# A change to a kernel

A Trainium2 kernel in Tile. Each change is traced through the code before it is run; then its result is given, and at the end why.

## The inputs

From the reference program:

~~~python
D_MODEL = 2048
BATCH = 1
SEQ = 256
DEPTH = 1
CHUNK = 128
SGU_GROUPS = 8
SGU_GROUP_DIM = D_MODEL // 16
SGU_WIDTH = SGU_GROUPS * SGU_GROUP_DIM
FOX_HEADS = 8
HEAD_DIM = 128
FOX_WIDTH = FOX_HEADS * HEAD_DIM
Q_BLOCK = 128
N_GROUPS = 4
EXPERTS_PER_GROUP = 8
N_EXPERTS = N_GROUPS * EXPERTS_PER_GROUP
TOP_K = 2
D_EXPERT = D_MODEL // 4
EXPERT_BLOCK = 128
EPS = 1e-6
OFF_U = 0
OFF_V = OFF_U + SGU_WIDTH
OFF_Q = OFF_V + SGU_WIDTH
OFF_K = OFF_Q + FOX_WIDTH
OFF_VA = OFF_K + FOX_WIDTH
OFF_F = OFF_VA + FOX_WIDTH
OFF_GATE = OFF_F + FOX_HEADS
IN_COLS = OFF_GATE + 2 * D_MODEL
kernel_name = 'hybrid_sgu_fox_hmoe_block'
_drawn_inputs = setup_inputs
def setup_inputs(seed: int = 0) -> dict:
    key = jax.random.key(seed)
    ks = jax.random.split(key, 24)
    f32 = jnp.float32
    nrm = lambda k, shape, s: jax.random.normal(k, shape, f32) * s
    L = DEPTH
    return {
        'x': jax.random.normal(ks[0], (BATCH, SEQ, D_MODEL), f32),
        'norm1_g': 1.0 + nrm(ks[1], (L, D_MODEL), 0.05),
        'w_in': nrm(ks[2], (L, D_MODEL, IN_COLS), D_MODEL ** -0.5),
        'b_gate': nrm(ks[3], (L, 2 * D_MODEL), 0.1),
        'b_forget': 2.0 + nrm(ks[4], (L, FOX_HEADS), 0.5),
        'sgu_ln_g': 1.0 + nrm(ks[5], (L, SGU_WIDTH), 0.05),
        'sgu_ln_b': nrm(ks[6], (L, SGU_WIDTH), 0.05),
        'w_spatial': nrm(ks[7], (L, SGU_GROUPS, CHUNK, CHUNK), CHUNK ** -0.5),
        'b_spatial': 1.0 + nrm(ks[8], (L, SGU_GROUPS, CHUNK), 0.1),
        'q_norm_g': 1.0 + nrm(ks[9], (L, HEAD_DIM), 0.05),
        'k_norm_g': 1.0 + nrm(ks[10], (L, HEAD_DIM), 0.05),
        'w_proj_sgu': nrm(ks[11], (L, SGU_WIDTH, D_MODEL), SGU_WIDTH ** -0.5),
        'w_proj_fox': nrm(ks[12], (L, FOX_WIDTH, D_MODEL), FOX_WIDTH ** -0.5),
        'w_out': nrm(ks[13], (L, D_MODEL, D_MODEL), D_MODEL ** -0.5),
        'norm2_g': 1.0 + nrm(ks[14], (L, D_MODEL), 0.05),
        'w_router_group': nrm(ks[15], (L, D_MODEL, N_GROUPS), D_MODEL ** -0.5),
        'b_router_group': nrm(ks[16], (L, N_GROUPS), 0.01),
        'w_router_expert': nrm(ks[17], (L, D_MODEL, N_EXPERTS), D_MODEL ** -0.5),
        'b_router_expert': nrm(ks[18], (L, N_EXPERTS), 0.01),
        'w_expert_gate': nrm(ks[19], (L, N_EXPERTS, D_MODEL, D_EXPERT), D_MODEL ** -0.5),
        'w_expert_up': nrm(ks[20], (L, N_EXPERTS, D_MODEL, D_EXPERT), D_MODEL ** -0.5),
        'w_expert_down': nrm(ks[21], (L, N_EXPERTS, D_EXPERT, D_MODEL), D_EXPERT ** -0.5),
    }
def setup_inputs(seed=0):
    import zlib
    import numpy as np
    out = dict(_drawn_inputs(seed))
    spreads = {}
    factors = {'sgu_ln_b': 3.322, 'b_router_group': 5.253, 'b_router_expert': 3.875, 'k_norm_g': 2.794}
    for name, (base, spread) in spreads.items():
        noise = np.random.default_rng([zlib.crc32(name.encode()), seed]).standard_normal(out[name].shape)
        drawn = base * np.exp(spread * noise) if base else spread * noise
        out[name] = __import__('jax').numpy.asarray(drawn.astype(out[name].dtype))
    for name, factor in factors.items():
        out[name] = (out[name] * factor).astype(out[name].dtype)
    return out
~~~

## The kernel

This version passes the check below. Parts that the changes do not touch are left out, as marked.

~~~python
from collections import deque
from contextlib import ExitStack
import concourse.bass as bass
import concourse.tile as tile
from concourse import mybir
from concourse._compat import with_exitstack
from concourse.masks import make_identity
F32 = mybir.dt.float32
F32R = mybir.dt.float32r
BF16 = mybir.dt.bfloat16
I32 = mybir.dt.int32
AF = mybir.ActivationFunctionType
ALU = mybir.AluOpType
AX = mybir.AxisListType
P = 128
S = 256
D = 2048
NT = 2
KT = 16
SW = 1024
NH = 8
NG = 4
EPG = 8
# ... lines 24 to 33 stand in the diff
@with_exitstack
def hybrid_block(ctx: ExitStack, tc: tile.TileContext, a, out, dbg=None):
# ... lines 36 to 47 stand in the diff
    bsT = ctile([P, NH], F32, "bsT")
    bfr = ctile([P, NH], F32, "bfr")
    ident = ctile([P, P], F32, "ident")
    identb = ctile([P, P], BF16, "identb")
    onesb = ctile([P, P], BF16, "onesb")
    triu = ctile([P, P], F32, "triu")
    striub = ctile([P, P], BF16, "striub")
    onstril = ctile([P, 2, P], F32, "onstril")
    negtri = ctile([P, P], BF16, "negtri")
    mhalf = ctile([P, NH], F32, "mhalf")
    eps_t = ctile([P, 1], F32, "eps_t")
    rstd = ctile([P, NT], F32, "rstd")
    rstd2 = ctile([P, NT], F32, "rstd2")
# ... lines 61 to 68 stand in the diff
        t = small.tile([P, NH], F32, tag="rsq", name="rsq")[:, :n]
        nc.vector.tensor_tensor(t, v, y, ALU.mult)
# ... lines 71 to 77 stand in the diff
    fr = front.enter_context(tc.tile_pool(name="ring", bufs=2))
    sp = front.enter_context(tc.tile_pool(name="split", bufs=4))
    tp = front.enter_context(tc.tile_pool(name="ftmp", bufs=1))
    zp = front.enter_context(tc.tile_pool(name="zps", bufs=4, space=PSUM))
    trp = front.enter_context(tc.tile_pool(name="trps", bufs=2, space=PSUM))
    scp = front.enter_context(tc.tile_pool(name="scps", bufs=2, space=PSUM))
    hT = [hp.tile([P, KT, S], F32R, tag=f"hT{i}", name=f"hT{i}") for i in range(2)]
    sT = [hp.tile([P, NH, S], F32R, tag=f"sT{i}", name=f"sT{i}") for i in range(2)]
    oT = [hp.tile([P, NH, S], F32R, tag=f"oT{i}", name=f"oT{i}") for i in range(2)]
    used = {"ring": 0, "split": 0}
    wide = [True]
    def ring():
        used["ring"] += 1
        pool = ex if wide[0] and used["ring"] % 3 == 0 else fr
        return pool.tile([P, 8, 512], F32, tag="w", name="w")
    def split_tiles():
        used["split"] += 1
        pool, bufs = (ex, 2 // PER) if wide[0] and used["split"] % (6 // PER) >= 4 // PER else (sp, 4 // PER)
        return [pool.tile([P, PER * 512], F32R, tag=t, name=t, bufs=bufs) for t in ("wh", "wl")]
    warm = small.tile([P, 1], F32, tag="warm", name="warm", bufs=1)
    nc.vector.memset(warm, 0.0)
    nc.scalar.activation(warm, warm, AF.Copy)
    nc.scalar.dma_start(g1T, a["g1T"])
    xt = ring().rearrange("p a b -> p (a b)").rearrange("p (k t) -> p k t", k=KT)
    w0 = ring()
    cuts = [0, 2, 4, 8, 16]
    steps = [slice(i, j) for i, j in zip(cuts, cuts[1:])]
    for sl in steps:
        nc.sync.dma_start(xt[:, sl], a["xT"][:, sl])
        if sl.stop <= 8:
            nc.sync.dma_start(w0[:, sl], a["w_in"][0][:, sl])
    nc.gpsimd.memset(mhalf, -0.5)
    nc.gpsimd.memset(eps_t, EPS)
    make_identity(nc, ident)
    nc.gpsimd.memset(onesb, 1.0)
    nc.gpsimd.memset(onstril, 1.0)
    def affine(o, i, op, cm, pat, fill):
        nc.gpsimd.affine_select(out=o, in_=i, compare_op=op, fill=fill, base=0,
                                pattern=[[pat, P]], channel_multiplier=cm)
    affine(triu, onstril[:, 0], ALU.is_ge, -1, 1, 0.0)
    affine(onstril[:, 1], onstril[:, 1], ALU.is_gt, 1, -1, 0.0)
    affine(striub, onesb, ALU.is_gt, -1, 1, 0.0)
    nc.gpsimd.memset(negtri, 0.0)
    affine(negtri, negtri, ALU.is_ge, 1, -1, NEG)
    nc.gpsimd.tensor_copy(identb, ident)
    ii = small.tile([P, CAP], I32, tag="ii", name="ii", bufs=1)
    nc.gpsimd.iota(ii, pattern=[[1, CAP]], base=1, channel_multiplier=0)
    nc.gpsimd.tensor_copy(iota1, ii)
    nc.vector.tensor_tensor(low, iota1[:, 0:EPG].unsqueeze(1).to_broadcast([P, EPG, EPG]),
                            iota1[:, 0:EPG].unsqueeze(2).to_broadcast([P, EPG, EPG]), ALU.is_lt)
    nc.vector.tensor_scalar(desc, iota1[:, 0:EPG], -1.0, float(EPG + 1), ALU.mult, ALU.add)
    for kt in range(KT):
        nc.scalar.activation(hT[0][:, kt], xt[:, kt], AF.Copy, scale=g1T[:, kt:kt + 1])
        nc.vector.scalar_tensor_tensor(hT[1][:, kt], xt[:, kt], g1T[:, kt:kt + 1], hT[0][:, kt].bitcast(F32),
                                       ALU.mult, ALU.subtract)
    side = deque()
    def tick(n):
        while n > 0 and side:
            try:
                next(side[0])
# ... lines 138 to 140 left out
    def flush():
        while side:
            tick(1)
    def product(halves, lhs, first=None, width=512, rate=1, hook=None):
        z = [zp.tile([P, 512], F32, tag="z", name="z")[:, :width] for _ in range(NT)]
# ... lines 146 to 148 left out
        for src, kt0 in halves:
            if first is None or c:
                w = ring()[:, :, :width]
                cut = 4 if first is not None else 8
                for i in range(0, 8, cut):
                    nc.sync.dma_start(w[:, i:i + cut], src[:, i:i + cut])
            else:
                w = first
            for j in range(0, 8, per):
                wv = w[:, j:j + per]
                wh, wl = (t.rearrange("p (a b) -> p a b", a=per) for t in split_tiles())
                nc.scalar.activation(wh, wv, AF.Copy)
                nc.vector.tensor_tensor(wl, wv, wh.bitcast(F32), ALU.subtract)
                for i in range(per):
                    kt = kt0 + j + i
                    for tb in range(NT):
                        hi = lhs[0][:, kt, tb * P:(tb + 1) * P]
                        lo = lhs[1][:, kt, tb * P:(tb + 1) * P]
# ... lines 167 to 170 left out
                    if hook is not None:
# ... lines 172 to 174 left out
    def z_chunk(c, first=None, rate=1, hook=None):
        src = a["w_in"][c]
        return product([(src[:, 0:8], 0), (src[:, 8:16], 8)], hT, first, rate=rate, hook=hook)
    def tr_tile():
        return trp.tile([P, 4, P], F32, tag="tr", name="ps")
    def zt_tile():
        return tp.tile([P, 512], F32, tag="zt", name="zt", bufs=4)
    def evac_act(zz, dst, func, c0):
        for tb in range(NT):
            nc.scalar.activation(dst[:, tb, c0:c0 + 512], zz[tb], func, scale=rstd[:, tb:tb + 1])
            yield
    def split_out(dst, idx, ps):
        nc.scalar.activation(dst[0][idx], ps, AF.Copy)
        nc.vector.tensor_tensor(dst[1][idx], ps, dst[0][idx].bitcast(F32), ALU.subtract)
    T = ExitStack()
    tpool = T.enter_context(tc.tile_pool(name="tpool", bufs=1))
# ... lines 191 to 194 left out
    nc.sync.dma_start(x1, a["x"])
    lng = tpool.tile([P, 2, SW], F32, tag="t3", name="lng")
    wf = ex.tile([P, 512], F32, tag="bg", name="wf", bufs=2)[:, :KT * NH].rearrange("p (a b) -> p a b", a=KT)
# ... lines 198 to 205 left out
    def first_side():
        for tb in range(NT):
            nc.scalar.activation(v_sb.rearrange("p a b -> p (a b)"), x1[:, tb], AF.Square, accum_out=ss[:, tb, 0:1])
            yield
        sv = small.tile([P, NT], F32, tag="sv", name="sv")
# ... lines 211 to 215 left out
        for tb in range(NT):
# ... lines 217 to 235 left out
    def sgu_side(z3):
        yield from evac_act(z3, u_sb, AF.Gelu_apprx_tanh, 512)
        for g in range(NH):
            sl = slice(g * P, (g + 1) * P)
            s_ps = scp.tile([P, 512], F32, tag="sc", name="s_ps")[:, :S].rearrange("p (a b) -> p a b", a=NT)
# ... lines 241 to 243 left out
        for tb in range(NT):
# ... lines 245 to 254 left out
        fq_ps = scp.tile([P, 512], F32, tag="sc", name="fq_ps")[:, :S]
# ... lines 256 to 265 left out
        f_ps = scp.tile([P, 512], F32, tag="sc", name="f_ps")
        for tb in range(NT):
# ... lines 268 to 271 left out
        for tb in range(NT):
# ... lines 273 to 282 left out
    def qk_side(zz, which, c, dst):
        for tb in range(NT):
# ... lines 285 to 306 left out
            else:
                nc.vector.tensor_scalar(d, ps, qkg[:, 1:2], None, ALU.mult)
            yield
    def attention_side(qT, kT, va):
        for h in range(NH):
            dr = tpool.tile([P, 3, P], F32, tag="dr", name="dr", bufs=1)
            nc.vector.tensor_scalar(dr[:, 0], onstril[:, 1], lf[:, 0, h:h + 1], None, ALU.mult)
            nc.vector.tensor_scalar(dr[:, 1:3], onstril, lf[:, 1, h:h + 1], None, ALU.mult)
            sc = scp.tile([P, 512], F32, tag="sc", name="sc")
            b0, b1 = sc[:, 0:P], sc[:, P:3 * P]
            nc.tensor.matmul(b0, qT[:, h, 0:P], kT[:, h, 0:P], start=True, stop=False)
            nc.tensor.matmul(b0, triu, dr[:, 0], start=False, stop=False)
            nc.tensor.matmul(b0, identb, negtri, start=False, stop=True)
            nc.tensor.matmul(b1, qT[:, h, P:S], kT[:, h], start=True, stop=False)
            nc.tensor.matmul(b1, triu, dr[:, 1:3].rearrange("p a b -> p (a b)"), start=False, stop=False)
            nc.tensor.matmul(sc[:, P:2 * P], onstril[:, 0], dr[:, 0], start=False, stop=False)
            nc.tensor.matmul(sc[:, 2 * P:3 * P], identb, negtri, start=False, stop=True)
            yield
            mx = small.tile([P, 2], F32, tag="mx", name="mx")
# ... lines 326 to 328 left out
            yield
            pr = tpool.tile([P, 3 * P], F32, tag="pr", name="pr", bufs=2)
            sm = small.tile([P, 2], F32, tag="sm", name="sm")
            nc.scalar.activation(pr[:, 0:P], b0, AF.Exp, bias=mx[:, 0:1], accum_out=sm[:, 0:1])
            nc.scalar.activation(pr[:, P:3 * P], b1, AF.Exp, bias=mx[:, 1:2], accum_out=sm[:, 1:2])
            yield
# ... lines 335 to 337 left out
            yield
            ps = tr_tile()
            for i in range(3):
                nc.tensor.transpose(ps[:, i], pr[:, i * P:(i + 1) * P], ident)
            pT = tpool.tile([P, 3 * P], F32, tag="pT", name="pT", bufs=2)
            nc.vector.tensor_copy(pT, ps[:, 0:3].rearrange("p a b -> p (a b)"))
            yield
            ops = trp.tile([P, 512], F32, tag="tr", name="ops")[:, :S]
            hc = slice(h * P, (h + 1) * P)
            nc.tensor.matmul(ops, va[:, 0, hc], pT[:, 0:S], start=True, stop=False)
            nc.tensor.matmul(ops[:, P:S], va[:, 1, hc], pT[:, S:3 * P], start=False, stop=True)
            split_out(oT, (slice(None), h), ops)
            yield
    side.append(first_side())
    z2 = z_chunk(2, hook=load_ln)
    flush()
    side.append(evac_act(z2, u_sb, AF.Gelu_apprx_tanh, 0))
    z3 = z_chunk(3)
    load_small([(ws, "wsT"), (bsT, "bsT"), (wf, "wf"), (bfr, "b_forget"), (qkg, "qkg")])
    nc.gpsimd.affine_select(out=ws, in_=ws, compare_op=ALU.is_ge, fill=0.0, base=0,
                            pattern=[[0, NH], [1, P]], channel_multiplier=-1)
    flush()
    side.append(sgu_side(z3))
    side.append(forget_side())
    zz = z_chunk(4, rate=2)
    flush()
    qT = tpool.tile([P, NH, S], F32, tag="t1", name="qT")
    kT = tpool.tile([P, NH, S], F32, tag="t2", name="kT")
    va = tpool.tile([P, NT, SW], F32, tag="t3", name="va")
    for i in range(4):
        side.append(qk_side(zz, i // 2, i % 2, (qT, kT)[i // 2]))
        zz = z_chunk(5 + i)
        flush()
    side.append(evac_act(zz, va, AF.Copy, 0))
    zz = z_chunk(9)
    flush()
    load_small([(g2T, "g2T"), (wr, "wr"), (br, "br"), (g2p, "g2p")])
    side.append(evac_act(zz, va, AF.Copy, 512))
    side.append(attention_side(qT, kT, va))
    def gate_side(zz, w, n, t):
        bg = ex.tile([P, 512], F32, tag="bg", name="bg", bufs=2)
        c0 = w * D + n * 512
        nc.scalar.dma_start(bg, a["b_gate"][c0:c0 + 512].partition_broadcast(P))
        for tb in range(NT):
            nc.vector.scalar_tensor_tensor(t[tb], zz[tb], rstd[:, tb:tb + 1], bg, ALU.mult, ALU.add)
            yield
            nc.scalar.activation(t[tb], t[tb], AF.Tanh, scale=0.5)
            yield
    def y_side(y, t):
        for tb in range(NT):
            nc.vector.scalar_tensor_tensor(t[tb], t[tb], 1.0, y[tb], ALU.add, ALU.mult)
            yield
    def m_side(y2, t, n):
        for tb in range(NT):
            nc.vector.scalar_tensor_tensor(t[2 + tb], t[2 + tb], 1.0, y2[tb], ALU.add, ALU.mult)
            yield
            m = ex.tile([P, NT, 512], F32, tag="m", name="m")[:, tb]
            nc.vector.tensor_tensor(m, t[tb], t[2 + tb], ALU.add)
            yield
            ps = tr_tile()
            for i in range(4):
                nc.tensor.transpose(ps[:, i], m[:, i * P:(i + 1) * P], ident)
            ix = (slice(None), slice(4 * n, 4 * n + 4), slice(tb * P, (tb + 1) * P))
            nc.scalar.activation(mT[0][ix], ps, AF.Copy, scale=0.5)
            nc.vector.scalar_tensor_tensor(mT[1][ix], ps, 0.5, mT[0][ix].bitcast(F32), ALU.mult, ALU.subtract)
            yield
    mT = None
    for n in range(4):
        zs = z_chunk(10 + 2 * n, rate=1 if n else 2)
        if mT is None:
            z_first = zs
            zs = None
        else:
            flush()
            t = [zt_tile() for _ in range(4)]
            side.append(gate_side(zs, 0, n, t[0:2]))
        zf = z_chunk(11 + 2 * n, rate=1 if n else 2)
        flush()
        if mT is None:
            T.close()
            mp = front.enter_context(tc.tile_pool(name="mp", bufs=1))
            mT = [mp.tile([P, KT, S], F32R, tag=f"mT{i}", name=f"mT{i}") for i in range(2)]
            t = [zt_tile() for _ in range(4)]
            side.append(gate_side(z_first, 0, n, t[0:2]))
        side.append(gate_side(zf, 1, n, t[2:4]))
        src = a["w_proj"][n]
        y1 = product([(src[:, 0:8], 0)], sT, rate=2)
        flush()
        side.append(y_side(y1, t[0:2]))
        y2 = product([(src[:, 8:16], 0)], oT)
        flush()
        side.append(m_side(y2, t, n))
# ... lines 430 to 454 stand in the diff
        k0 = c0 // P
        for tb in range(NT):
            xs = x1[:, tb, c0:c0 + width]
            nc.vector.tensor_tensor(xs, xs, zz[tb], ALU.add)
            yield
            sq = zt_tile()[:, :width]
            nc.scalar.activation(sq, xs, AF.Square, accum_out=ss[:, tb, b:b + 1])
            ps = tr_tile()[:, :nk]
            for i in range(nk):
                nc.tensor.transpose(ps[:, i], xs[:, i * P:(i + 1) * P], ident)
            yield
            xT = zt_tile().rearrange("p (a b) -> p a b", a=4)[:, :nk]
            nc.vector.tensor_tensor(xT, ps, g2T[:, k0:k0 + nk].unsqueeze(2).to_broadcast([P, nk, P]), ALU.mult)
            yield
            for i in range(nk):
# ... lines 470 to 476 stand in the diff
        src = a["w_out"][n][:, :, o:o + width]
        def hook(c):
            if b == 0 and c == 12:
                flush()
                hps.close()
# ... lines 482 to 491 stand in the diff
    s2 = small.tile([P, NT], F32, tag="s2", name="s2")
# ... lines 493 to 499 stand in the diff
    if dbg is not None:
        nc.sync.dma_start(dbg[:, 0:2 * D], x1.rearrange("p a b -> p (a b)"))
        nc.sync.dma_start(dbg[:, 2 * D:2 * D + 72], lg.rearrange("p a b -> p (a b)"))
    pools[1] = ctx.enter_context(tc.tile_pool(name="rb", bufs=1))
    mo = ctx.enter_context(tc.tile_pool(name="moe", bufs=1))
    gup = ctx.enter_context(tc.tile_pool(name="gup", bufs=2, space=PSUM))
    trm = ctx.enter_context(tc.tile_pool(name="trm", bufs=1, space=PSUM))
# ... lines 507 to 515 stand in the diff
            for _ in range(n):
                nc.tensor.matmul(ps, onesb, onesb, start=True, stop=True)
    def rt(shape, name, dt=F32):
        return mo.tile(shape, dt, tag=name, name=name)
    def over(t, n):
        return t.unsqueeze(2).to_broadcast([P, t.shape[1], n])
    tt, ts, stt = nc.vector.tensor_tensor, nc.vector.tensor_scalar, nc.vector.scalar_tensor_tensor
    red = nc.vector.tensor_reduce
    def first_max(v, n, name):
        mx = rt([P, NT], name + "m")
        red(mx, v, AX.X, ALU.max)
        k = rt([P, NT, n], name + "k")
        tt(k, v, over(mx, n), ALU.is_equal)
        tt(k, k, desc[:, EPG - n:].unsqueeze(1).to_broadcast([P, NT, n]), ALU.mult)
        km = rt([P, NT], name + "km")
        red(km, k, AX.X, ALU.max)
        oh = rt([P, NT, n], name + "oh")
        tt(oh, k, over(km, n), ALU.is_equal)
        return mx, oh
    gl = lg[:, :, 0:NG]
    gm, goh = first_max(gl, NG, "g")
    gd = rt([P, NT, NG], "gd")
    tt(gd, gl, over(gm, NG), ALU.subtract)
    nc.scalar.activation(gd, gd, AF.Exp)
    pick = rt([P, NT, NG, EPG], "pick")
    goh4 = goh.unsqueeze(3).to_broadcast([P, NT, NG, EPG])
    tt(pick, lg[:, :, NG:].rearrange("p t (g e) -> p t g e", g=NG), goh4, ALU.mult)
    e8 = rt([P, NT, EPG], "e8")
    red(e8, pick.rearrange("p t g e -> p t e g"), AX.X, ALU.add)
    sq4 = [P, NT, EPG, EPG]
    bt = mo.tile(sq4, F32, tag="th", name="bt", bufs=2)
    be = mo.tile(sq4, F32, tag="th", name="be", bufs=2)
    ei = e8.unsqueeze(3).to_broadcast(sq4)
    ej = e8.unsqueeze(2).to_broadcast(sq4)
    tt(be, ej, ei, ALU.is_equal)
    tt(bt, ej, ei, ALU.is_gt)
    tt(be, be, low.unsqueeze(1).to_broadcast(sq4), ALU.mult)
    tt(bt, bt, be, ALU.add)
    rank = rt([P, NT, EPG], "rank")
    red(rank, bt, AX.X, ALU.add)
    oh12 = rt([P, NT, EPG], "oh12")
    ts(oh12, rank, 1.0, None, ALU.is_le)
    oo = rt([P, NT, NE], "oo")
    ob = rt([P, NT, NE], "ob", BF16)
    for o in (ob, oo):
        tt(o.rearrange("p t (g e) -> p t g e", g=NG), goh4, oh12.unsqueeze(2).to_broadcast([P, NT, NG, EPG]), ALU.mult)
    keep_warm(WARM[-2])
    c_ps = scm.tile([P, 512], F32, tag="sc", name="c_ps")
    nc.tensor.matmul(c_ps[:, 0:NE], striub, ob[:, 0], start=True, stop=True)
    nc.tensor.matmul(c_ps[:, NE:2 * NE], striub, ob[:, 1], start=True, stop=False)
    nc.tensor.matmul(c_ps[:, NE:2 * NE], onesb, ob[:, 0], start=False, stop=True)
    nc.tensor.matmul(c_ps[:, 2 * NE:3 * NE], onesb, ob[:, 0], start=True, stop=False)
    nc.tensor.matmul(c_ps[:, 2 * NE:3 * NE], onesb, ob[:, 1], start=False, stop=True)
    pos1 = rt([P, NT, NE], "pos1")
    stt(pos1, c_ps[:, 0:2 * NE].rearrange("p (t e) -> p t e", t=NT), 1.0, oo, ALU.add, ALU.mult)
    cnt = rt([P, NE], "cnt")
    gw = rt([P, NT, NE], "gw")
    keep_warm(WARM[-1])
    def gates():
        oh1 = rt([P, NT, EPG], "oh1")
        oh2 = rt([P, NT, EPG], "oh2")
        ts(oh1, rank, 0.0, None, ALU.is_equal)
        ts(oh2, rank, 1.0, None, ALU.is_equal)
        w1 = rt([P, NT], "w1")
        w2 = rt([P, NT], "w2")
        gs = rt([P, NT], "gs")
        red(gs, gd, AX.X, ALU.add)
        md = rt([P, NT, EPG], "md")
        tt(md, oh2, oh1, ALU.subtract)
        tt(md, md, e8, ALU.mult)
        red(w2, md, AX.X, ALU.add)
        nc.scalar.activation(w2, w2, AF.Exp)
        ts(w1, w2, 1.0, None, ALU.add)
        tt(w1, w1, gs, ALU.mult)
        nc.vector.reciprocal(w1, w1)
        tt(w2, w2, w1, ALU.mult)
        for tb in range(NT):
            ts(oh1[:, tb], oh1[:, tb], w1[:, tb:tb + 1], None, ALU.mult)
            stt(oh1[:, tb], oh2[:, tb], w2[:, tb:tb + 1], oh1[:, tb], ALU.mult, ALU.add)
# ... lines 595 to 631 stand in the diff
        nc.scalar.activation(t, g_ps, AF.Tanh, scale=0.5)
        stt(t, t, 1.0, g_ps, ALU.add, ALU.mult)
        stt(t, t, 0.5, u_ps, ALU.mult, ALU.mult)
        h_ps = trm.tile([P, 512], F32, tag="tr", name="h_ps")[:, :P]
        nc.tensor.transpose(h_ps, t, ident)
# ... lines 637 to 654 stand in the diff
            base = rt([P, NE], "base")
            cum = rt([P, NE], "cum")
            nc.vector.tensor_copy(cum, nb)
            for sh in (1, 2, 4, 8, 16):
                nc.vector.tensor_copy(base, cum)
                tt(cum[:, sh:], base[:, sh:], base[:, :NE - sh], ALU.add)
# ... lines 661 to 669 stand in the diff
    def overflow_block(base, cum, ix, piof):
        ind = rt([P, NE], "ind")
        t = rt([P, NE], "indt")
        ts(t, cum, ix, None, ALU.is_gt)
        stt(ind, base, ix, t, ALU.is_le, ALU.mult)
        sc1 = rt([P, 4], "sc1")
        tt(t, ind, base, ALU.mult)
        red(sc1[:, 0:1], t, AX.X, ALU.add)
        tt(t, ind, iota1, ALU.mult)
# ... lines 679 to 691 stand in the diff
                tt(t, src[:, tb], ind, ALU.mult)
                red(pv[:, tb, i:i + 1], t, AX.X, ALU.add)
# ... lines 694 to 745 stand in the diff
        for tb in range(NT):
# ... lines 747 to 768 stand in the diff
    tt(nbx, over(cnt, 7), thr.unsqueeze(1).to_broadcast([P, NE, 7]), ALU.is_gt)
    nb = rt([P, NE], "nb")
    red(nb, nbx, AX.X, ALU.add)
    nov = rt([P, 1], "nov")
# ... lines 773 to 819 stand in the diff
    c = np.ascontiguousarray
    def ktile(w):
        return w.reshape(-1, P, w.shape[1]).transpose(1, 0, 2)
    def chunks(w):
        return [ktile(w[:, i:i + 512]) for i in range(0, w.shape[1], 512)]
    x = g["x"][0]
    w = g["w_in"][0]
    order = [w[:, SW:2 * SW], w[:, 0:SW], w[:, 2 * SW:5 * SW]]
    g0 = 5 * SW + NH
    for n in range(4):
        order += [w[:, g0 + n * 512:g0 + (n + 1) * 512], w[:, g0 + D + n * 512:g0 + D + (n + 1) * 512]]
    wp = np.concatenate([g["w_proj_sgu"][0], g["w_proj_fox"][0]], axis=0)
    return {
        "x": c(x.reshape(NT, P, D).transpose(1, 0, 2)),
# ... lines 834 to 840 stand in the diff
        "b_gate": c(g["b_gate"][0]),
        "ln_g": c(g["sgu_ln_g"][0]),
        "ln_b": c(g["sgu_ln_b"][0]),
        "wsT": c(g["w_spatial"][0].transpose(2, 0, 1)),
        "bsT": c(g["b_spatial"][0].T),
        "qkg": c(np.stack([g["q_norm_g"][0], g["k_norm_g"][0]], axis=1)),
        "w_proj": c(np.stack(chunks(wp))),
# ... lines 848 to 855 stand in the diff
    import concourse.bacc as bacc
    from concourse.bass_utils import run_bass_kernel_spmd
    arrays = layout(inputs)
    nc = bacc.Bacc("TRN2", target_bir_lowering=False, num_devices=1)
    a, feed = {}, {}
    for name, v in arrays.items():
        feed[f"in_{name}_dram"] = v
        a[name] = nc.dram_tensor(f"in_{name}_dram", v.shape, mybir.dt.from_np(v.dtype), kind="ExternalInput").ap()
    o = nc.dram_tensor("out_0_dram", (S, D), F32, kind="ExternalOutput").ap()
    with tile.TileContext(nc) as tc:
        hybrid_block(tc, a, o)
    r = run_bass_kernel_spmd(nc, [feed], core_ids=[0])
    return r.results[0]["out_0_dram"].reshape(1, S, D)
~~~

## The check

Each version is built for the chip and then run in the instruction-level simulator with its race detector on. The run must end, and the outputs must be finite and agree with the reference within bounds. A version can fail by a data race, a semaphore race, a deadlock, NaN or inf, wrong values, a read of memory that it has not written, or a refusal by the build. The simulator fills memory that was never written with NaN and refuses most reads of bytes that still belong to an earlier tile. Tile gives a tile its slot at its first write; tiles of one tag take their slots in the order in which the code first writes them, while other ready work may be reordered; a deadlock over slots is found when the kernel is built.

## Change 1, to the kernel above

~~~diff
--- before.py
+++ after.py
@@ -24,10 +24,14 @@
 NE = NG * EPG
 DE = 512
 CAP = 32
+SL = 4 * CAP
 EPS = 1e-6
 PER = 1
-FINE = 3
 LAST = ((0, 512), (512, 512), (1024, 512), (1536, 256), (1792, 256))
+QW = 2048
+RING = 16
+AHEAD = 12
+FRONT = ("g1T", "g2T", "wr", "br", "qkg", "bsT", "bfr", "identb", "triu", "onstril", "negtri", "mhalf", "eps_t", "ss", "rstd")
 WARM = (20, 10, 10, 10, 0, 0, 0)
 OVER_AT = 1
 NEG = -1.0e30
@@ -36,12 +40,14 @@
     nc = tc.nc
     PSUM = bass.MemoryType.PSUM
     cp = ctx.enter_context(tc.tile_pool(name="const", bufs=1))
+    front = ExitStack()
+    fc = front.enter_context(tc.tile_pool(name="fconst", bufs=1))
     def ctile(shape, dt, name):
-        return cp.tile(shape, dt, tag=name, name=name)
+        return (fc if name in FRONT else cp).tile(shape, dt, tag=name, name=name)
     x1 = ctile([P, NT, D], F32, "x1")
     g1T = ctile([P, KT], F32, "g1T")
     g2T = ctile([P, KT], F32, "g2T")
-    g2p = ctile([P, KT], F32, "g2p")
+    g2p = ctile([P, 4, 4], F32, "g2p")
     wr = ctile([P, KT, NG + NE], F32, "wr")
     br = ctile([P, NG + NE], F32, "br")
     qkg = ctile([P, 2], F32, "qkg")
@@ -61,8 +67,9 @@
     ss = ctile([P, NT, 5], F32, "ss")
     desc = ctile([P, EPG], F32, "desc")
     iota1 = ctile([P, CAP], F32, "iota1")
+    lg = ctile([P, NT, NG + NE], F32, "lg")
     low = ctile([P, EPG, EPG], F32, "low")
-    small = ctx.enter_context(tc.tile_pool(name="small", bufs=2))
+    small = front.enter_context(tc.tile_pool(name="small", bufs=2))
     def rsqrt(y, v):
         n = v.shape[1]
         nc.gpsimd.tensor_tensor(y, v, mhalf[:, :n], ALU.pow)
@@ -71,7 +78,6 @@
         nc.vector.tensor_tensor(t, t, y, ALU.mult)
         nc.vector.tensor_scalar(t, t, -0.5, 1.5, ALU.mult, ALU.add)
         nc.vector.tensor_tensor(y, y, t, ALU.mult)
-    front = ExitStack()
     hps = ExitStack()
     hp = hps.enter_context(tc.tile_pool(name="hp", bufs=1, side="right"))
     ex = hps.enter_context(tc.tile_pool(name="ex", bufs=1, side="right"))
@@ -430,25 +436,27 @@
     pools = [None, None]
     names = ("we_g", "we_u", "we_d")
     ew, slots = [], []
-    def expert_parts(i):
-        if i < 4:
-            slots.append(pools[i // 3].tile([P, KT * DE], F32, tag=f"ew{i}", name=f"ew{i}"))
-        t = slots[i % 4]
-        src = a[names[i % 3]][i // 3 * P:(i // 3 + 1) * P]
+    last = 12 * NE - 4
+    def quarter(t):
+        if t < RING:
+            slots.append(pools[t >= AHEAD].tile([P, QW], F32, tag=f"ew{t}", name=f"ew{t}"))
+        e, m, c = t // 12, t // 4 % 3, t % 4
         ew.append(t)
-        if i == 3 * NE - 1:
-            parts = [[v.rearrange("p (j n) -> p j n", j=4)[:, :, c:c + n] for v in (t, src)] for c, n in LAST]
+        w = slots[t % RING]
+        src = a[names[m]]
+        if m < 2:
+            nc.sync.dma_start(w, src[(4 * e + c) * P:(4 * e + c + 1) * P])
+        elif t < last:
+            nc.sync.dma_start(w, src[e * P:(e + 1) * P, c * QW:(c + 1) * QW])
         else:
-            n = 2 if i < 8 else 4 if i >= 3 * NE - FINE else 1
-            w = KT * DE // n
-            parts = [[v[:, c * w:(c + 1) * w] for v in (t, src)] for c in range(n)]
-        for o, f in parts:
-            nc.sync.dma_start(o, f)
-            yield
-    def load_expert(upto):
-        while len(ew) < min(upto, 3 * NE):
-            for _ in expert_parts(len(ew)):
-                pass
+            wv = w.rearrange("p (j n) -> p j n", j=4)
+            sv = src[e * P:(e + 1) * P].rearrange("p (j n) -> p j n", j=4)
+            for c0, n in LAST:
+                if c0 // 512 == c:
+                    nc.sync.dma_start(wv[:, :, c0 % 512:c0 % 512 + n], sv[:, :, c0:c0 + n])
+    def load(upto):
+        while len(ew) < min(upto, 12 * NE):
+            quarter(len(ew))
     r_ps = [scp.tile([P, 512], F32, tag="sc", name="r_ps")[:, :NG + NE] for _ in range(NT)]
     def out_side(zz, b, c0, width):
         nk = width // P
@@ -470,7 +478,8 @@
                 kt = k0 + i
                 nc.tensor.matmul(r_ps[tb], xT[:, i], wr[:, kt], start=(kt == 0), stop=(kt == KT - 1))
             yield
-    ahead = (None for i in range(3) for _ in expert_parts(i))
+    def ahead(n):
+        load(min(len(ew) + n, AHEAD))
     blocks = [(0, 512), (512, 512), (1024, 512), (1536, 256), (1792, 256)]
     for b, (c0, width) in enumerate(blocks):
         n, o = divmod(c0, 512)
@@ -482,10 +491,10 @@
                 wide[0] = False
                 pools[0] = ctx.enter_context(tc.tile_pool(name="ra", bufs=1, side="right"))
             if b > 0 and c == 8:
-                next(ahead, None)
+                ahead(2)
         zz = product([(src[:, 0:8], 0), (src[:, 8:16], 8)], mT, width=width, hook=hook)
         if b > 0:
-            next(ahead, None)
+            ahead(2)
         flush()
         side.append(out_side(zz, b, c0, width))
     flush()
@@ -493,7 +502,6 @@
     nc.vector.tensor_reduce(s2, ss, AX.X, ALU.add)
     nc.vector.tensor_scalar(s2, s2, 1.0 / D, EPS, ALU.mult, ALU.add)
     rsqrt(rstd2, s2)
-    lg = small.tile([P, NT, 36], F32, tag="lg", name="lg", bufs=1)
     for tb in range(NT):
         nc.vector.scalar_tensor_tensor(lg[:, tb], r_ps[tb], rstd2[:, tb:tb + 1], br, ALU.mult, ALU.add)
     front.close()
@@ -507,9 +515,7 @@
     yp = ctx.enter_context(tc.tile_pool(name="yp", bufs=1, space=PSUM))
     xgp = ctx.enter_context(tc.tile_pool(name="xgp", bufs=2, space=PSUM))
     scm = ctx.enter_context(tc.tile_pool(name="scm", bufs=2, space=PSUM))
-    for _ in ahead:
-        pass
-    load_expert(4)
+    load(RING)
     def keep_warm(n):
         if n:
             ps = trm.tile([P, 512], F32, tag="tr", name="ps")[:, :P]
@@ -595,37 +601,53 @@
         tt(gw.rearrange("p t (g e) -> p t g e", g=NG), goh4, oh1.unsqueeze(2).to_broadcast([P, NT, NG, EPG]), ALU.mult)
         nc.vector.tensor_copy(cnt, c_ps[:, 2 * NE:3 * NE])
     acc = mo.tile([P, NT, D], F32, tag="acc", name="acc")
-    SL = 4 * CAP
-    def gather(q):
+    def gather(e, sel=None):
+        if sel is None:
+            sel = mo.tile([P, NT, CAP], F32, tag="sel", name="sel", bufs=2)
+            for tb in range(NT):
+                ts(sel[:, tb], iota1, pos1[:, tb, e:e + 1], rstd2[:, tb:tb + 1], ALU.is_equal, ALU.mult)
+        x_ps = xgp.tile([P, 512], F32, tag="xg", name="x_ps")
+        for tb in range(NT):
+            for c in range(4):
+                nc.tensor.matmul(x_ps[32 * c:32 * c + 32], sel[:, tb], x1[:, tb, c * 512:(c + 1) * 512],
+                                 start=(tb == 0), stop=(tb == NT - 1))
+        xg = mo.tile([P, 512], F32, tag="xg", name="xg")
+        nc.scalar.activation(xg, x_ps, AF.Copy)
+        t_ps = xgp.tile([P, 4, SL], F32, tag="xg", name="t_ps")
+        for i in range(4):
+            nc.tensor.transpose(t_ps[:, i], xg[:, i::4], ident)
+        xT = mo.tile([P, 4, 4, CAP], F32, tag="xT", name="xT", bufs=2)
+        tt(xT, t_ps.rearrange("p i (c s) -> p i c s", c=4), g2p.unsqueeze(3).to_broadcast([P, 4, 4, CAP]), ALU.mult)
+        return xT
+    def turned(eq, name):
+        gt_ps = trm.tile([P, 512], F32, tag="tr", name="gt_ps")
+        for tb in range(NT):
+            nc.tensor.transpose(gt_ps[:, tb * P:(tb + 1) * P], eq[:, tb].rearrange("p a b -> p (a b)"), ident)
+        gt = mo.tile([P, S], F32, tag="gt", name=name, bufs=2)
+        nc.vector.tensor_copy(gt, gt_ps[:, :S])
+        return gt
+    def group_gates(q):
         es = slice(4 * q, 4 * q + 4)
-        eq = mo.tile([P, NT, 4, CAP], F32, tag="eq", name="eq", bufs=2)
+        eq = mo.tile([P, NT, 4, CAP], F32, tag="eq", name="eq")
         tt(eq, pos1[:, :, es].unsqueeze(3).to_broadcast([P, NT, 4, CAP]),
            iota1.unsqueeze(1).unsqueeze(1).to_broadcast([P, NT, 4, CAP]), ALU.is_equal)
-        sel = mo.tile([P, NT, SL], F32, tag="sel", name="sel", bufs=2)
-        for tb in range(NT):
-            ts(sel[:, tb], eq[:, tb].rearrange("p a b -> p (a b)"), rstd2[:, tb:tb + 1], None, ALU.mult)
-        xT = mo.tile([P, KT, SL], F32, tag="xT", name="xT", bufs=2)
-        for k4 in range(4):
-            ps = xgp.tile([P, 4, SL], F32, tag="xg", name="ps")
+        tt(eq, eq, gw[:, :, es].unsqueeze(3).to_broadcast([P, NT, 4, CAP]), ALU.mult)
+        return turned(eq, "gt")
+    def one_gates(pos, g):
+        eq = mo.tile([P, NT, 4, CAP], F32, tag="eq", name="eq")
+        for tb in range(NT):
+            ts(eq[:, tb], iota1.unsqueeze(1).to_broadcast([P, 4, CAP]), pos(tb), g(tb), ALU.is_equal, ALU.mult)
+        return turned(eq, "gq")
+    def hidden(xT, t, piece=None):
+        ps = gup.tile([P, 512], F32, tag="gu", name="ps")[:, :P]
+        for c in range(4):
+            w = (slots[(t + c) % RING] if piece is None else piece(c)).rearrange("p (i d) -> p i d", i=4)
             for i in range(4):
-                for tb in range(NT):
-                    nc.tensor.matmul(ps[:, i], x1[:, tb, 4 * k4 + i::KT], sel[:, tb], start=(tb == 0), stop=(tb == NT - 1))
-            tt(xT[:, 4 * k4:4 * k4 + 4], ps, over(g2p[:, 4 * k4:4 * k4 + 4], SL), ALU.mult)
-        if q == 0:
-            gates()
-        tt(eq, eq, gw[:, :, es].unsqueeze(3).to_broadcast([P, NT, 4, CAP]), ALU.mult)
-        gt_ps = trm.tile([P, 512], F32, tag="tr", name="gt_ps")
-        for tb in range(NT):
-            nc.tensor.transpose(gt_ps[:, tb * P:(tb + 1) * P], eq[:, tb].rearrange("p a b -> p (a b)"), ident)
-        gt = mo.tile([P, S], F32, tag="gt", name="gt", bufs=2)
-        nc.vector.tensor_copy(gt, gt_ps[:, :S])
-        return xT, gt
-    def hidden(xT, el, wt):
-        ps = gup.tile([P, 512], F32, tag="gu", name="ps")[:, :P]
-        for kt in range(KT):
-            for j in range(4):
-                nc.tensor.matmul(ps[32 * j:32 * j + 32], xT[:, kt, el * CAP:(el + 1) * CAP], wt[:, kt, j::4],
-                                 start=(kt == 0), stop=(kt == KT - 1))
+                for j in range(4):
+                    nc.tensor.matmul(ps[32 * j:32 * j + 32], xT[:, i, c], w[:, i, j::4],
+                                     start=(c + i == 0), stop=(c + i == 6))
+            if piece is None:
+                load(t + c + 1 + RING)
         return ps
     def silu_mul(g_ps, u_ps):
         t = mo.tile([P, P], F32, tag="th", name="t", bufs=2)
@@ -637,18 +659,33 @@
         h = mo.tile([P, 4, CAP], F32, tag="h", name="h", bufs=2)
         nc.scalar.activation(h, h_ps.rearrange("p (a b) -> p a b", a=4), AF.Copy)
         return h
-    def down(h, wd, y, p0):
+    def down(h, t, y, p0):
         y_ps = yp.tile([P, 512], F32, tag="y", name="y_ps")
         for j in range(4):
+            w = slots[(t + j) % RING]
             for c in range(4):
-                nc.tensor.matmul(y_ps[32 * c:32 * c + 32], h[:, j], wd[:, j, c * 512:(c + 1) * 512],
+                nc.tensor.matmul(y_ps[32 * c:32 * c + 32], h[:, j], w[:, c * 512:(c + 1) * 512],
                                  start=(j == 0), stop=(j == 3))
+            load(t + j + 1 + RING)
         for c in range(4):
             o, i = y[p0:p0 + CAP, c * 512:(c + 1) * 512], y_ps[32 * c:32 * c + 32]
             if c % 2:
                 nc.scalar.activation(o, i, AF.Copy)
             else:
                 nc.vector.tensor_copy(o, i)
+    def columns(h, w, gq, cs):
+        n = cs.stop - cs.start
+        y_ps = gup.tile([P, 512], F32, tag="gu", name="y_ps")[:, :n]
+        for j in range(4):
+            nc.tensor.matmul(y_ps[32 * j:32 * j + 32], h[:, j], w[:, j], start=True, stop=True)
+        yl = mo.tile([P, 512], F32, tag="xg", name="yl")
+        m = min(n, 256)
+        for i in range(0, n, m):
+            nc.scalar.activation(yl[:, i:i + m], y_ps[:, i:i + m], AF.Copy)
+        for tb in range(NT):
+            ps = scm.tile([P, 512], F32, tag="sc", name="ps")[:, :n]
+            nc.tensor.matmul(ps, gq[:, tb * P:(tb + 1) * P], yl[:, :n], start=True, stop=True)
+            tt(acc[:, tb, cs], acc[:, tb, cs], ps, ALU.add)
     def overflow():
         n_over = nc.values_load(novi[0:1, 0:1], min_val=0, max_val=15)
         with tc.If(n_over > 0):
@@ -661,9 +698,10 @@
             tt(base, cum, nb, ALU.subtract)
             ix = rt([P, 1], "ix")
             nc.vector.memset(ix, 0.0)
-            pio = rt([P, 4], "pio", I32)
-            nc.gpsimd.iota(pio, pattern=[[1, 4]], base=0, channel_multiplier=4)
-            piof = rt([P, 4], "piof")
+            pio = rt([P, 5, 4], "pio", I32)
+            nc.gpsimd.iota(pio[:, 0], pattern=[[P, 4]], base=0, channel_multiplier=1)
+            nc.gpsimd.iota(pio[:, 1:], pattern=[[4, 4], [1, 4]], base=0, channel_multiplier=16)
+            piof = rt([P, 5, 4], "piof")
             nc.vector.tensor_copy(piof, pio)
             with tc.For_i(0, n_over, 1):
                 overflow_block(base, cum, ix, piof)
@@ -679,13 +717,13 @@
         red(sc1[:, 1:2], t, AX.X, ALU.add)
         tt(sc1[:, 2:3], ix, sc1[:, 0:1], ALU.subtract)
         ts(sc1[:, 2:3], sc1[:, 2:3], 1.0, float(CAP), ALU.add, ALU.mult)
-        ts(sc1[:, 3:4], sc1[:, 1:2], -1.0, float(4 * P), ALU.add, ALU.mult)
-        rowf = rt([P, 4], "rowf")
-        ts(rowf, piof, sc1[:, 3:4], None, ALU.add)
-        row = rt([P, 4], "row", I32)
+        rowf = rt([P, 5, 4], "rowf")
+        for sl, n in ((slice(0, 1), 4 * P), (slice(1, 5), 16 * P)):
+            ts(sc1[:, 3:4], sc1[:, 1:2], -1.0, float(n), ALU.add, ALU.mult)
+            ts(rowf[:, sl], piof[:, sl], sc1[:, 3:4], None, ALU.add)
+        row = rt([P, 5, 4], "row", I32)
         nc.vector.tensor_copy(row, rowf)
-        sel = rt([P, NT, CAP], "selo")
-        geq = rt([P, NT, CAP], "geqo")
+        sel = mo.tile([P, NT, CAP], F32, tag="sel", name="selo", bufs=2)
         pv = rt([P, NT, 2], "pv")
         for i, src in ((0, pos1), (1, gw)):
             for tb in range(NT):
@@ -694,52 +732,23 @@
         for tb in range(NT):
             ts(pv[:, tb, 0:1], pv[:, tb, 0:1], sc1[:, 2:3], None, ALU.subtract)
             ts(sel[:, tb], iota1, pv[:, tb, 0:1], rstd2[:, tb:tb + 1], ALU.is_equal, ALU.mult)
-            ts(geq[:, tb], iota1, pv[:, tb, 0:1], pv[:, tb, 1:2], ALU.is_equal, ALU.mult)
-        xo = mo.tile([P, KT, CAP], F32, tag="xo", name="xo")
-        ps = xgp.tile([P, 4, SL], F32, tag="xg", name="ps").rearrange("p a b -> p (a b)").rearrange("p (k c) -> p k c", c=CAP)
-        for kt in range(KT):
-            for tb in range(NT):
-                nc.tensor.matmul(ps[:, kt], x1[:, tb, kt::KT], sel[:, tb], start=(tb == 0), stop=(tb == NT - 1))
-        tt(xo, ps, over(g2p, CAP), ALU.mult)
-        gt_ps = trm.tile([P, 512], F32, tag="tr", name="gt_ps")
-        for tb in range(NT):
-            nc.tensor.transpose(gt_ps[0:CAP, tb * P:(tb + 1) * P], geq[:, tb], ident)
-        gt = rt([P, S], "gto")
-        nc.vector.tensor_copy(gt[0:CAP], gt_ps[0:CAP, :S])
-        wo = mo.tile([P, KT, SL], F32, tag="xT", name="wo", bufs=2).rearrange("p a b -> p (a b)")
-        def piece(name, i):
-            t = wo
-            nc.gpsimd.indirect_dma_start(
-                out=t, out_offset=None, in_=a[name].rearrange("r (i c) -> (r i) c", i=4),
-                in_offset=bass.IndirectOffsetOnAxis(ap=row[:, i:i + 1], axis=0))
-            return t
-        hs = []
-        for name in names[:2]:
-            h_ps = gup.tile([P, 512], F32, tag="gu", name="h_ps")[:, :P]
-            for i in range(4):
-                w = piece(name, i).rearrange("p (k d) -> p k d", k=4)
-                for k in range(4):
-                    kt = 4 * i + k
-                    for j in range(4):
-                        nc.tensor.matmul(h_ps[32 * j:32 * j + 32], xo[:, kt], w[:, k, j::4],
-                                         start=(kt == 0), stop=(kt == KT - 1))
-            hs.append(h_ps)
-        h = silu_mul(*hs)
-        y = mo.tile([P, D], F32, tag="y", name="yo")
-        y_ps = yp.tile([P, 512], F32, tag="y", name="y_ps")
-        for j in range(4):
-            w = piece("we_d", j)
-            for c in range(4):
-                nc.tensor.matmul(y_ps[32 * c:32 * c + 32], h[:, j], w[:, c * 512:(c + 1) * 512],
-                                 start=(j == 0), stop=(j == 3))
+        xo = gather(None, sel)
+        gq = one_gates(lambda tb: pv[:, tb, 0:1], lambda tb: pv[:, tb, 1:2])
+        wo = mo.tile([P, D], F32, tag="y", name="wo")
+        def rows(o, src, ix):
+            nc.gpsimd.indirect_dma_start(out=o, out_offset=None, in_=src,
+                                         in_offset=bass.IndirectOffsetOnAxis(ap=ix, axis=0))
+        def piece(name):
+            def f(c):
+                rows(wo, a[name], row[:, 0, c:c + 1])
+                return wo
+            return f
+        h = silu_mul(*(hidden(xo, None, piece(n)) for n in names[:2]))
         for c in range(4):
-            nc.vector.tensor_copy(y[0:CAP, c * 512:(c + 1) * 512], y_ps[32 * c:32 * c + 32])
-        for c in range(4):
-            for tb in range(NT):
-                cs = slice(c * 512, (c + 1) * 512)
-                ps = scm.tile([P, 512], F32, tag="sc", name="ps")
-                nc.tensor.matmul(ps, gt[0:CAP, tb * P:(tb + 1) * P], y[0:CAP, cs], start=True, stop=True)
-                tt(acc[:, tb, cs], acc[:, tb, cs], ps, ALU.add)
+            wv = wo.rearrange("p (j n) -> p j n", j=4)
+            for j in range(4):
+                rows(wv[:, j], a["we_d"].rearrange("r (k n) -> (r k) n", n=512), row[:, 1 + j, c:c + 1])
+            columns(h, wv, gq, slice(c * 512, (c + 1) * 512))
         ts(ix, ix, 1.0, None, ALU.add)
     def scatter(q, y, gt, c):
         cs = slice(c * 512, (c + 1) * 512)
@@ -747,22 +756,8 @@
             ps = scm.tile([P, 512], F32, tag="sc", name="ps")
             nc.tensor.matmul(ps, gt[:, tb * P:(tb + 1) * P], y[:, cs], start=True, stop=True)
             tt(acc[:, tb, cs], (x1 if q == 0 else acc)[:, tb, cs], ps, ALU.add)
-    def last_columns(h, wd, gq, yl, c0, n):
-        cs = slice(c0, c0 + n)
-        y_ps = gup.tile([P, 512], F32, tag="gu", name="y_ps")[:, :n]
-        for j in range(4):
-            nc.tensor.matmul(y_ps[32 * j:32 * j + 32], h[:, j], wd[:, j, cs], start=True, stop=True)
-        if n == 512:
-            nc.scalar.activation(yl[:, c0:c0 + n // 2], y_ps[:, :n // 2], AF.Copy)
-            nc.scalar.activation(yl[:, c0 + n // 2:c0 + n], y_ps[:, n // 2:], AF.Copy)
-        else:
-            nc.scalar.activation(yl[:, cs], y_ps, AF.Copy)
-        for tb in range(NT):
-            ps = scm.tile([P, 512], F32, tag="sc", name="ps")[:, :n]
-            nc.tensor.matmul(ps, gq[:, tb * P:(tb + 1) * P], yl[:, cs], start=True, stop=True)
-            tt(acc[:, tb, cs], acc[:, tb, cs], ps, ALU.add)
-            nc.sync.dma_start(out[tb * P:(tb + 1) * P, cs], acc[:, tb, cs])
     nxt = gather(0)
+    gates()
     thr = rt([P, 7], "thr")
     ts(thr, iota1[:, 0:7], float(CAP), None, ALU.mult)
     nbx = rt([P, NE, 7], "nbx")
@@ -773,47 +768,33 @@
     red(nov, nb, AX.X, ALU.add)
     novi = rt([P, 1], "novi", I32)
     nc.vector.tensor_copy(novi, nov)
-    for q in range(NE // 4):
-        xT, gt = nxt
-        y = mo.tile([P, D], F32, tag="y", name="y")
-        if q == NE // 4 - 1:
+    for e in range(NE):
+        q, el = divmod(e, 4)
+        xT, t = nxt, 12 * e
+        g_ps = hidden(xT, t)
+        u_ps = hidden(xT, t + 4)
+        if el == 0:
+            y = mo.tile([P, D], F32, tag="y", name="y")
+            gt = group_gates(q)
+        if e < NE - 1:
+            nxt = gather(e + 1)
+        else:
+            gq = one_gates(lambda tb: pos1[:, tb, e:e + 1], lambda tb: gw[:, tb, e:e + 1])
             nc.gpsimd.memset(y[3 * CAP:], 0.0)
-            eq = mo.tile([P, NT, 4, CAP], F32, tag="eq", name="eq", bufs=2)
-            e1 = slice(NE - 1, NE)
-            for tb in range(NT):
-                ts(eq[:, tb], iota1.unsqueeze(1).to_broadcast([P, 4, CAP]), pos1[:, tb, e1], gw[:, tb, e1],
-                   ALU.is_equal, ALU.mult)
-            gq_ps = trm.tile([P, 512], F32, tag="tr", name="gq_ps")
-            for tb in range(NT):
-                nc.tensor.transpose(gq_ps[:, tb * P:(tb + 1) * P], eq[:, tb].rearrange("p a b -> p (a b)"), ident)
-            gq = mo.tile([P, S], F32, tag="gt", name="gq", bufs=2)
-            nc.vector.tensor_copy(gq, gq_ps[:, :S])
-        for el in range(4):
-            e = 4 * q + el
-            wg, wu = (slots[(3 * e + i) % 4].rearrange("p (k d) -> p k d", k=KT) for i in range(2))
-            wd = slots[(3 * e + 2) % 4].rearrange("p (j n) -> p j n", j=4)
-            g_ps = hidden(xT, el, wg)
-            load_expert(3 * e + 5)
-            u_ps = hidden(xT, el, wu)
-            load_expert(3 * e + 6)
-            h = silu_mul(g_ps, u_ps)
-            if e < NE - 1:
-                down(h, wd, y, el * CAP)
-                load_expert(3 * e + 7)
-            if el == 1 and q + 1 < NE // 4:
-                nxt = gather(q + 1)
-            if e == NE - 1:
-                for c in range(4):
-                    scatter(q, y, gt, c)
-                yl = mo.tile([P, KT, SL], F32, tag="xT", name="yl", bufs=2).rearrange("p a b -> p (a b)")
-                for i, (c0, n) in enumerate(LAST):
-                    keep_warm(WARM[i])
-                    last_columns(h, wd, gq, yl, c0, n)
-        if q < NE // 4 - 1:
+        h = silu_mul(g_ps, u_ps)
+        if e < NE - 1:
+            down(h, t + 8, y, el * CAP)
+        if el == 3:
             for c in range(4):
                 scatter(q, y, gt, c)
-        if q == OVER_AT:
+        if e == 4 * OVER_AT + 3:
             overflow()
+    for i, (c0, n) in enumerate(LAST):
+        keep_warm(WARM[i])
+        w = slots[(last + c0 // 512) % RING].rearrange("p (j n) -> p j n", j=4)[:, :, c0 % 512:c0 % 512 + n]
+        columns(h, w, gq, slice(c0, c0 + n))
+        for tb in range(NT):
+            nc.sync.dma_start(out[tb * P:(tb + 1) * P, c0:c0 + n], acc[:, tb, c0:c0 + n])
 def layout(inputs):
     import numpy as np
     g = {k: np.asarray(v) for k, v in inputs.items()}
@@ -834,7 +815,7 @@
         "xT": c(ktile(c(x.T))),
         "g1T": c(g["norm1_g"][0].reshape(KT, P).T),
         "g2T": c(g["norm2_g"][0].reshape(KT, P).T),
-        "g2p": c(g["norm2_g"][0].reshape(P, KT)),
+        "g2p": c(g["norm2_g"][0].reshape(4, P, 4).transpose(1, 2, 0)),
         "w_in": c(np.stack([t for o in order for t in chunks(o)])),
         "wf": c(ktile(w[:, 5 * SW:5 * SW + NH])),
         "b_forget": c(g["b_forget"][0]),
@@ -848,8 +829,8 @@
         "w_out": c(np.stack(chunks(g["w_out"][0]))),
         "wr": c(ktile(np.concatenate([g["w_router_group"][0], g["w_router_expert"][0]], axis=1))),
         "br": c(np.concatenate([g["b_router_group"][0], g["b_router_expert"][0]])),
-        "we_g": c(g["w_expert_gate"][0].reshape(NE * P, KT * DE)),
-        "we_u": c(g["w_expert_up"][0].reshape(NE * P, KT * DE)),
+        "we_g": c(g["w_expert_gate"][0].reshape(NE * 4 * P, 4 * DE)),
+        "we_u": c(g["w_expert_up"][0].reshape(NE * 4 * P, 4 * DE)),
         "we_d": c(g["w_expert_down"][0].reshape(NE * P, 4 * D)),
     }
 def kernel(**inputs):
~~~

### Trace

1. Hunks in diff order.
- Constants: `SL`, `QW = 2048`, `RING = 16`, `AHEAD = 12` and the name list `FRONT`.
- `ctile`: names in `FRONT` go to pool `fconst`, inside `front`. `small` moves into `front`, `lg` into constants, and `g2p` becomes [P,4,4].
- Expert loads: four 32 KiB slots become sixteen 8 KiB slots `ew0..ew15`; `ahead` becomes a function.
- `gather` works per expert through `x_ps`, `xg`, `t_ps`, `xT`. Gates split into `group_gates` and `one_gates`. `hidden` reads ring slots.
- `down` reads four slots; `columns` replaces `last_columns`.
- Overflow: `pio`, `rowf`, `row` are [P,5,4], `wo` takes tag `y`, and the path uses `columns`.
- Main loop runs over e = 0..31, with the last columns after it. Host layouts of `g2p`, `we_g`, `we_u` change.

2. Lifetime of the `FRONT` tiles. After `front.close()` the printed code uses `ident`, `onesb`, `striub`, `desc`, `iota1`, `low`, `lg`, `g2p`, `rstd2` and `x1`. None is in `FRONT`. `mhalf` is read in `rsqrt(rstd2, s2)`, and `br` and `r_ps` in the `lg` loop, all before the close. `small` has no printed tile after `s2`. The list holds.

3. Is the pool nesting still last in, first out? On the left: `const`, then `fconst`, `small`, `ring`, `split`, `ftmp`, then `tpool` closed by `T.close()`, then `mp`. No `ctx` pool lies above `fconst` on that side when front closes. On the right, `hp` and `ex` close before `ra` opens. Closes.

4. Space. `ra` holds 12 × 8 = 96 KiB against 3 × 32 = 96 before; `rb` holds 4 × 8 = 32 against 32. `lg` leaves `small` (bufs=1) for constants, the same bytes. In `moe`, the two `xT` buffers shrink from 8 KiB to 2 KiB each, `sel` shrinks, and `xo`, `geqo`, `gto` vanish; `xg` adds 2 KiB. After the close the front constants are freed too. PSUM after the close is gup 2, trm 1, yp 1, xgp 2, scm 2, which is 8 banks. No growth.

5. Ring loads. For t = 12e+4m+c, `t // 4 % 3` gives m and `t % 4` gives c. `ahead(2)` is called twice for each of b = 1..4, 16 quarters capped at 12, so `pools[t >= AHEAD]` never reaches the unopened `pools[1]`. `load(RING)` then adds 12..15 after `rb` opens.
First trip e=0: `hidden(xT, 0)` reads slot 0, then `load(17)` issues quarter 16 into slot 0. The write is coded after its reads, so Tile orders it.
Middle e=7: t=84, len(ew)=100, slots 4..7 read, quarters 100..103 follow into 4..7.
End: e=30, t=360; `hidden(xT, 364)` at c=0 calls `load(381)`, quarter 380 into slot 12, which is slot 364%16=12, just read. Quarter 383 comes with t+c=367. e=31 reads 372..379 for gate and up, then `(last + c0 // 512) % RING` gives 12..15. Nothing is missing, nothing overwritten early.

6. Accumulation flags in `hidden`. Is `c + i == 6` reached early? With c, i ≤ 3 the sum 6 occurs only at (3,3), and sum 0 only at (0,0). Each j writes its own quadrant at 32j. The Trainium skill's page "PSUM — Partial Sum Buffer" states that `first_mm` clears the bank only over the quadrants written, so the four groups in a bank coexist. The same covers `x_ps`: tb=0 starts in each quadrant, tb=1 adds.

7. Index algebra of `gather`. `x_ps[32c+s, n]` holds feature 512c+n. `xg[:, i::4]` picks n=4p+i, so the transpose leaves `t_ps[p, i, 32c+s]` = feature 512c+4p+i. `g2p` is reshape(4,P,4).transpose(1,2,0), i.e. [p,i,c] from the same feature. `we_g` row (4e+c)P+p, column i·512+d is feature 4(cP+p)+i, also 512c+4p+i. `hidden` pairs `xT[:, i, c]` with `w[:, i, ...]` of quarter c. They match. `tt(xT, t_ps..., g2p...)` has one PSUM input, which VectorE may take, and fp32 output in SBUF.

8. `down`: `h[:, j]` holds hidden unit 4m+j at partition m; `we_d` row m, columns j·2048.. holds that unit. Quarter j is `c * QW`. Match. For t ≥ 380 each quarter is a column block viewed [P,4,512]; block 3 gets the pieces 1536 and 1792, at offsets 0 and 256. All columns are written before `columns` reads them.

9. `columns`: partial products of unit set j lie in partitions 32j..32j+31, and `one_gates` repeats the same gates four times, so the second matmul sums over j. For n=512 two ScalarE copies of 256, for n=256 one. All of `yl[:, :n]` is written. `acc` is written by `scatter` with q==0, before any `columns`.

10. Is `y` rows 96..127 of group 7 read unwritten? `down` is skipped for e=31, but `nc.gpsimd.memset(y[3 * CAP:], 0.0)` comes in that trip before the `scatter` at el==3. It is in SBUF, so GpSimd may write it. Rows 0..95 come from e=28..30. For earlier groups, all four `down` calls precede `scatter`.

11. Slots of the shared tags. `y` has one buffer: group 1 is last read by `scatter` at e=7, then `wo` takes it in overflow, then group 2 first writes it at e=8. `xT` has two: `gather(8)` is coded before overflow, so one stays live and `xo` takes that of expert 7, whose `hidden` is over. `gt` has two: at e=31 `gt` and `gq`. `xg` serves `xg`, and later `yl`, each dead before the next. `x_ps` and `t_ps` take the two `xg` banks; in `turned` and `silu_mul` the one `tr` bank is read out before the next writer. No cycle appears.

12. Overflow rows. `iota1` starts at 1, so `sc1[:,1:2]` is e+1 and the added term is e·512 or e·2048. Gate rows: p+128c+512e, equal to (4e+c)P+p. Down rows: 16p+4j+c+2048e over the view with n=512; column j·2048+c·512 is k=4j+c, so the row is (128e+p)·16+k. Maximum 65535, exact in fp32. `row[:, 1 + j, c:c + 1]` matches. `hidden` with t=None never evaluates `slots[...]` or `load` because `piece` is given. The repeated writes of `wo` by the indirect DMAs come after matmul reads of the same tile, and the dependency is on the tile.

13. Is `gw` or `cnt` read before it is written? `gates()` follows `gather(0)`, which reads only `pos1`, `rstd2`, `x1`; `nbx` reads `cnt` after `gates()`, `group_gates(0)` later still. `load_small`'s body is left out; it receives `g2p` as a 3-D tile with a 3-D array, as it does `wr`.

14. Weighing. No fault survives. The riskiest new access is the ring write of quarter t+16, closed by `load(t + c + 1 + RING)` standing after the matmuls that read the same slot. The next riskiest is the new overflow index, closed by the algebra in step 12. The forecast is a pass, the remaining doubt lying in the dynamic loop and left-out helpers.

Verdict before the run: it passes the check (chance of passing: 87 in 100).

### Result

The version passed the check.

## Why change 1 passed

A near version deadlocked:

~~~text
DeadlockException: Deadlock detected!
Tile xT_7387 (needed by I-7305, BassTileConditionalBlock from kernel.py::691) is waiting for a slot of tag 'xT' (without tag= or offset=, a tile's tag is its name) of pool 'moe' (bufs=2); only 1 of that tag's slots is held (by xT_7232), but this control-flow block can't start until as many are free as its body uses.
If the tiles on a line above must be live at the same time, raise bufs= for their tag or give some of them another tag.
  line 846, in kernel: with tile.TileContext(nc) as tc:
~~~

From that version to this one:

~~~diff
--- before.py
+++ after.py
@@ -679,5 +679,5 @@
         for j in range(4):
             nc.tensor.matmul(y_ps[32 * j:32 * j + 32], h[:, j], w[:, j], start=True, stop=True)
-        yl = mo.tile([P, 512], F32, tag="xT", name="yl", bufs=2)
+        yl = mo.tile([P, 512], F32, tag="xg", name="yl")
         m = min(n, 256)
         for i in range(0, n, m):
~~~

The weak place is the scratch tile `yl` in `columns`, which also runs inside the `tc.If` body of `overflow()`. When that block is reached after e=7, `nxt = gather(e + 1)` has already produced `xT` for expert 8, and e=8 reads it only after the block. One of the two `xT` slots is therefore held across it.

The rule comes from the message: a control-flow block "can't start until as many are free as its body uses". In the near version the body took tag `xT` for `xo`, through `gather(None, sel)`, and for every `yl`. That asks for both slots while `xT_7232`, likely gather(8)'s tile, holds one, and its last readers come after the block. `xo` being dead before `columns` does not help, because the demand is made for the whole block.

Here `yl = mo.tile([P, 512], F32, tag="xg", name="yl")` leaves `xo` as the body's only `xT` tile, so one free slot is enough. Tag `xg` has one SBUF slot, and gather(8)'s `xg` was last read by its own transposes, so nothing holds it across the block. Inside the body, `xg` and the four `yl` tiles follow one another.

On a chip. No chip run of this version is shown, and a pass in the simulator leaves that open.

The trace in hindsight. The forecast was right. Step 11 decided it: it kept gather(8)'s `xT` live, gave `xo` the other slot and put `yl` on `xg`. It reasoned by order of use and missed that the block asks for all its slots before it starts; step 14 then ranked the ring write as riskiest.

Step 2 is false in "`small` has no printed tile after `s2`": `rsqrt(rstd2, s2)` takes the `rsq` tile there, still before the close. Step 13 is false in "reads only `pos1`, `rstd2`, `x1`": `gather(0)` also reads `iota1`, `ident` and `g2p`.

Step 13 rests partly on `load_small`, whose body is left out. The pass settles that `g2p` loads and that the block builds.

To carry over. When a helper called inside a `tc.If` body takes a tile from a shared tag, count all the slots that body uses of the tag against those free at the block's start, with a prefetched tile that is read after the block counted as held.
